# A change to a kernel

A Trainium2 kernel in raw Bass. Each change is traced through the code before it is run; then its result is given, and at the end why.

## The inputs

From the reference program:

~~~python
D_MODEL = 1024
BATCH = 1
SEQ = 256
DEPTH = 2
N_A_LAYERS = DEPTH // 2
N_B_LAYERS = DEPTH - N_A_LAYERS
D_FF = 2816
FFN_HALF = 0.5
EPS = 1e-6
MEM_TOKENS = 256
MEM_HEADS = 4
MEM_HEAD_DIM = 64
MEM_WIDTH = MEM_HEADS * MEM_HEAD_DIM
MIX_WIDTH = D_MODEL - MEM_WIDTH
CONV_CH = MIX_WIDTH
CONV_WIDTH = 3
MLA_HEADS = 6
QK_NOPE_DIM = 128
QK_ROPE_DIM = 64
QK_HEAD_DIM = QK_NOPE_DIM + QK_ROPE_DIM
V_HEAD_DIM = 128
Q_LORA_RANK = 384
KV_LORA_RANK = 256
ROPE_THETA = 10000.0
Q_BLOCK = 128
MEM_LEN = 256
D_RG = 1024
RG_BLOCKS = 4
RG_BLOCK = D_RG // RG_BLOCKS
RG_C = 8.0
CONV_W = 4
D_ML = 1024
ML_HEADS = 4
ML_HEAD_DIM = D_ML // ML_HEADS
ML_CHUNK = 128
D_XA = 1024
XA_HEADS = 4
XA_HEAD_DIM = D_XA // XA_HEADS
N_BRANCH = 3
N_IN = 2 * D_RG + 2 * D_ML + 2 * ML_HEADS + D_XA + N_BRANCH * D_MODEL
D_FF_2 = 3584
N_EXPERTS = 8
TOP_K = 2
MOE_BLOCK = 128
N_DENSE = (DEPTH + 1) // 2
N_MOE = DEPTH // 2
_drawn_inputs = setup_inputs
def setup_inputs(seed=0):
    out = dict(first_inputs(seed))
    for name, value in second_inputs(seed + 1).items():
        if name != "x":
            out[name + "_2"] = value
    return out
def setup_inputs(seed=0):
    import zlib
    import numpy as np
    out = dict(_drawn_inputs(seed))
    spreads = {}
    factors = {'mem_norm_g': 8.0,
     'g_mem_q': 8.0,
     'g_mem_k': 8.0,
     'g_q_lora': 8.0,
     'g_q_nope': 8.0,
     'g_q_rope': 8.0,
     'kv_norm_g': 6.234,
     'g_ckv': 7.4,
     'g_k_nope': 8.0,
     'g_k_rope': 8.0,
     'conv_rg_b_2': 182.032,
     'rg_b_a_2': 200.0,
     'rg_b_x_2': 200.0,
     'conv_ml_b_2': 11.475,
     'ml_b_i_2': 64.0,
     'ml_norm_g_2': 23.34,
     'mem_norm_g_2': 8.0,
     'b_merge_2': 3.699,
     'router_b_2': 39.36,
     'conv_rg_w_2': 22.352,
     'rg_w_a_2': 64.0,
     'rg_w_x_2': 64.0,
     'rg_lambda_2': 64.0,
     'norm_ffn_g_2': 8.0,
     'w_br_rg_2': 8.0}
    for name, (base, spread) in spreads.items():
        noise = np.random.default_rng([zlib.crc32(name.encode()), seed]).standard_normal(out[name].shape)
        drawn = base * np.exp(spread * noise) if base else spread * noise
        out[name] = jnp.asarray(drawn.astype(out[name].dtype))
    for name, factor in factors.items():
        out[name] = (out[name] * factor).astype(out[name].dtype)
    return out
~~~

## The kernel

This version passes the check below. Parts that the changes do not touch are left out, as marked.

~~~python
from contextlib import ExitStack
import numpy as np
import concourse.bass as bass
from concourse import mybir
F32 = mybir.dt.float32
F32R = mybir.dt.float32r
I32 = mybir.dt.int32
ACT = mybir.ActivationFunctionType
ALU = mybir.AluOpType
AXX = mybir.AxisListType.X
PARTS = 128
TOK = 256
TT = TOK // PARTS
D = 1024
# ... lines 15 to 24 left out
HEADS, HD = 4, 256
EXPERTS = 8
SLOTS = 128
# ... lines 28 to 30 left out
BODY = 6
# ... lines 32 to 36 left out
def unit_plan():
# ... lines 38 to 50 left out
    start, at = {}, 0
    for name, n in plan:
        start[name] = at
        at += n
    return plan, start, at
# ... lines 56 to 70 left out
def param_plan():
    cols = [("norm_g", 6 * KT), ("mem_norm_g", 2 * KT), ("g_mem_q", 2), ("g_mem_k", 2), ("conv_w", 3 * CT),
# ... lines 73 to 76 left out
            ("b_merge", 2 * 3 * KT), ("norm_ffn_g", 2 * KT), ("final_g", KT), ("w_if", 2 * KT * 2 * HEADS),
            ("b_if", 4), ("router_w", KT * EXPERTS), ("router_b", EXPERTS)]
    at, out = 0, {}
    for name, n in cols:
        out[name] = (at, n)
        at += n
    return out, at
PARAM, PARAM_COLS = param_plan()
def const_plan():
    cols = [("ident", PARTS), ("ones", 256), ("blocks", PARTS), ("rot", PARTS), ("before", PARTS),
            ("slot", PARTS), ("causal", TT * TOK), ("causal_t", TT * TOK), ("pick", HEADS * TOK),
            ("inv_freq", 1), ("eps", 1)]
    at, out = 0, {}
    for name, n in cols:
        out[name] = (at, n)
        at += n
    return out, at
CONST, CONST_COLS = const_plan()
def constants():
    c = np.zeros((PARTS, CONST_COLS), np.float32)
    def put(name, a):
        at, n = CONST[name]
        c[:, at:at + n] = a.reshape(PARTS, n)
    p = np.arange(PARTS)
    put("ident", np.eye(PARTS))
# ... lines 102 to 111 left out
    put("slot", np.broadcast_to(p[None, :].astype(np.float32), (PARTS, PARTS)))
    own = p[:, None] + PARTS * np.arange(TT)[None, :]
# ... lines 114 to 116 left out
    pick = np.zeros((PARTS, HEADS, TOK), np.float32)
    for h in range(HEADS):
# ... lines 119 to 124 left out
    def add(self, name, n):
        self[name] = self.get(name, 0) + n
        return self[name]
    def now(self, name):
        return self.get(name, 0)
def two_blocks(nc, stream, experts, params, consts, positions, x_in, mem1, mem2, out):
    ctx = ExitStack()
    with ctx:
        def sb(name, shape, dt=F32):
            return ctx.enter_context(nc.sbuf_tensor(name, shape, dt))
        def sem(name):
            return ctx.enter_context(nc.semaphore(name))
        ring = sb("ring", [PARTS, RING, UNIT])
        half_hi = sb("half_hi", [PARTS, HALVES, HALF], F32R)
        half_lo = sb("half_lo", [PARTS, HALVES, HALF], F32R)
        h_hi = sb("h_hi", [PARTS, KT, TOK], F32R)
        h_lo = sb("h_lo", [PARTS, KT, TOK], F32R)
        hid_hi = sb("hid_hi", [PARTS, 2, 512], F32R)
        hid_lo = sb("hid_lo", [PARTS, 2, 512], F32R)
        kept = sb("kept", [PARTS, 7, KT * (TOK + 3)])
        with nc.sbuf_tensor("lent", [PARTS, 5, KT * (TOK + 3)], F32) as lent:
            pass
        expert_parts = sb("expert_parts", [PARTS, 2 * RING - 1, KT * (TOK + 3)], F32R)
        kept_pages, lent_pages = (0, 1, 2, 3, 6, 7, 8), (4, 5, 9, 10, 11)
        page_of = {i: kept[:, kept_pages.index(i), :] for i in kept_pages}
        page_of.update({i: lent[:, lent_pages.index(i), :] for i in lent_pages})
        par = sb("par", [PARTS, PARAM_COLS])
        con = sb("con", [PARTS, CONST_COLS])
        rs = sb("rs", [PARTS, 6 * TOK])
        sg = sb("sg", [PARTS, 2, 512])
        hid = sb("hid", [PARTS, 2, 512])
        at_s, at_p = hid[:, 0, :], hid[:, 1, :]
# ... lines 157 to 163 stand in the diff
        def page(i, tiles=KT, width=TOK):
            return page_of[i][:, 0:tiles * width].rearrange("p (k t) -> p k t", k=tiles)
        def padded(i, tiles, pad):
            return page_of[i][:, 0:tiles * (TOK + pad)].rearrange("p (k t) -> p k t", k=tiles)
        def P(name, i=0, n=1):
            at = PARAM[name][0] + i
            return par[:, at:at + n]
        def C(name, i=0, n=None):
            at, size = CONST[name]
            return con[:, at + i:at + i + (size if n is None else n)]
        X, H, SQ = page(0), page(1), page(2)
        ones = C("ones", 0, PARTS)
        pick = C("pick").rearrange("p (h t) -> p h t", h=HEADS)
# ... lines 177 to 192 left out
        sq_ready = sem("sq_ready")
# ... lines 194 to 221 left out
        w_ready = sem("w_ready")
        num_done = sem("num_done")
# ... lines 224 to 234 left out
        pick_ready = sem("pick_ready")
        gather_done = sem("gather_done")
        xs_ready = sem("xs_ready")
        gt_done = sem("gt_done")
        gt_ready = sem("gt_ready")
# ... lines 240 to 244 left out
        xs_hi_ready = sem("xs_hi_ready")
        ye_ready = sem("ye_ready")
        sc_out = sem("sc_out")
        moe_x = sem("moe_x")
# ... lines 249 to 254 left out
        def wait(eng, s, value):
            if type(value) is int and value <= 0:
# ... lines 257 to 261 left out
            def did(self, ins):
                ins.then_inc(self.s, 1)
                self.n = self.n + 1
# ... lines 265 to 268 left out
        def ffn_unit(u0, i):
            return u0 if type(i) is int and i == 0 else u0 + 3 * i - 1
# ... lines 271 to 279 left out
        def two(b):
            return b[:, :].rearrange("p (m t) -> p m t", m=2)
        def tokens(i, width):
            return page_of[i][:, 0:TT * width].rearrange("p (m c) -> p m c", m=TT)
# ... lines 284 to 303 left out
        x2 = tokens(3, D)
        onehot = page(7, 4, SLOTS)
        scat, ye = page(8, 1), page(6, 1, D)
        xs_hi, xs_lo = (h_hi[:, 4 * i:4 * i + 4, :].rearrange("p k t -> p (k t)").rearrange("p (k s) -> p k s", k=KT)
# ... lines 308 to 314 left out
        def _(sp):
# ... lines 316 to 318 left out
            for s in range(RING):
                sp.dma_start(ring[:, s, :], stream[s, :, :]).then_inc(unit_full[s], 16)
                if s == 1:
                    sp.dma_start(X, x_in).then_inc(loaded, 16)
            def reload(u, r=0):
# ... lines 324 to 327 left out
                at = u if type(r) is int else bass.ds(BODY * r + u, 1)
                sp.dma_start(ring[:, u % RING, :], stream[at, :, :]).then_inc(unit_full[u % RING], 16)
# ... lines 330 to 337 left out
            def expert_load(s, r, before=0):
                sp.wait_ge(moe_lo, 2 * BODY * r + 2 * (before + s - RING + 1))
                sp.dma_start(ring[:, s % RING, :], experts[s if type(r) is int else bass.ds(BODY * r + s, 1), :, :])\
# ... lines 341 to 346 left out
            with sp.Fori(1, EXPERTS * EXPERT_UNITS // BODY) as r:
# ... lines 348 to 350 left out
            passes = sp.value_load(cnt[0:1, 0:1], min_val=EXPERTS, max_val=2 * EXPERTS)
            with sp.If(passes > EXPERTS):
                with sp.Fori(0, EXPERTS * EXPERT_UNITS // BODY) as r:
                    for s in range(BODY):
                        expert_load(s, r, EXPERTS * EXPERT_UNITS)
# ... lines 356 to 359 left out
        def _(pool):
            pool.dma_start(angle[:, 0, :].bitcast(I32), positions).then_inc(pos_loaded, 16)
            def low(u, r=0):
                for s in range(2):
                    h = 2 * RANK[u] + s
                    pool.wait_ge(hi_ready, 2 * BODY * r + (h + 1))
                    nc.gpsimd.tensor_tensor(half_lo[:, h % HALVES, :], ring[:, u % RING, s * HALF:(s + 1) * HALF],
                                            half_hi[:, h % HALVES, :].bitcast(F32), ALU.subtract).then_inc(lo_ready, 1)
            def lows(name, n):
# ... lines 369 to 372 left out
                if loops:
                    with pool.Fori(0, loops) as r:
                        for s in range(BODY):
                            low(u0 + s, r)
                for u in range(u0 + BODY * loops, u0 + n):
                    low(u)
# ... lines 379 to 384 left out
        def _(pe):
            t = Tally()
            mm = nc.tensor.matmul
# ... lines 388 to 390 left out
            def half(u, s, r=0):
# ... lines 392 to 394 left out
            def products(dst, w_hi, w_lo, x_hi, x_lo, start, stop, shared=False):
                mm(dst, w_hi, x_hi, start=start, stop=False, skip_group_check=shared)
                mm(dst, w_hi, x_lo, start=False, stop=False, skip_group_check=shared)
                return mm(dst, w_lo, x_hi, start=False, stop=stop, skip_group_check=shared)
            def split_columns(b, u, r=0):
                for m in range(2):
                    w_hi, w_lo = half(u, m, r)
                    for k in range(KT):
                        cols = slice(k * PARTS, (k + 1) * PARTS)
# ... lines 404 to 406 left out
            def project(src, u0, n, token_major=False):
                p0 = t.add("bank", n) - n
                def one(u, p, r):
# ... lines 410 to 415 left out
                    for m in range(2):
                        for k in range(KT):
                            cols = w[:, k * 256:(k + 1) * 256]
                            if token_major:
                                last = mm(b[:, m * 256:m * 256 + 256], src[:, k, m * PARTS:(m + 1) * PARTS], cols,
                                          start=k == 0, stop=k == KT - 1)
                            else:
                                last = mm(b[:, m * 256:m * 256 + 256], cols[:, m * PARTS:(m + 1) * PARTS], src[:, k, :],
# ... lines 424 to 432 left out
            def norm(nk, gs, mat):
                pe.wait_ge(sq_ready, t.add("square", 1))
                t.add("norm", 1)
                for j in range(0, nk // gs, 2):
                    n = min(2, nk // gs - j)
                    wait(pe, rs_ready, t.now("rs"))
                    for s in range(n):
                        for k in range(gs):
                            last = mm(bank[3][:, s * 256:s * 256 + 256], mat, SQ[:, (j + s) * gs + k, :],
# ... lines 442 to 444 left out
            def stream_norm():
                wait(pe, rs_ready, t.now("rs"))
                for k in range(KT):
                    if k % 2 == 0:
                        pe.wait_ge(sq_ready, t.add("square", 1))
                    last = mm(bank[3][:, 0:TOK], ones, SQ[:, k, :], start=k == 0, stop=k == KT - 1)
# ... lines 451 to 458 left out
            def ffn(u0, nf):
# ... lines 460 to 463 left out
                def down(i, u, r=0):
                    pe.wait_ge(hid_ready, 2 * r + (h0 + i + 1))
                    for k in range(2):
                        w_hi, w_lo = half(u, k, r)
                        for m in range(KT):
                            cols = slice(m * PARTS, (m + 1) * PARTS)
# ... lines 470 to 486 left out
            def attention(heads, pieces, value, dv_tiles, dv, between=None):
                def scores(h):
# ... lines 489 to 491 left out
                    for q in range(TT):
                        ps = pieces(h)
                        for i, (a, c) in enumerate(ps):
                            last = mm(b[:, q * TOK:(q + 1) * TOK], a[:, q * PARTS:(q + 1) * PARTS], c,
                                      start=i == 0, stop=i == len(ps) - 1)
                    last.then_inc(sc_done, 1)
                def values(h):
# ... lines 499 to 501 left out
                    for q in range(TT):
                        for m in range(TT):
                            last = nc.tensor.transpose(bank[6][:, m * TOK + q * PARTS:m * TOK + (q + 1) * PARTS],
                                                       at_p[:, q * TOK + m * PARTS:q * TOK + (m + 1) * PARTS], C("ident"))
# ... lines 506 to 508 left out
                    for j in range(dv_tiles):
                        lo = 64 * (h % 2) if dv == 64 else 0
                        for m in range(TT):
                            last = mm(bank[7][lo:lo + dv, j * TOK:(j + 1) * TOK], value(h, j, m),
                                      at_t[:, m * TOK:(m + 1) * TOK], start=m == 0, stop=m == TT - 1)
# ... lines 514 to 522 left out
            def rope(src, tiles):
                for i in range(tiles):
                    wait(pe, rope_read, t.now("rope"))
                    mm(bank[3][:, 0:TOK], C("rot"), src[:, i, :], start=True, stop=True).then_inc(rope_done, 1)
                    t.add("rope", 1)
            def quad(src, u, kt, width, tiles):
                w = unit(u)
                wait(pe, quad_read, t.now("quad"))
                for m in range(tiles):
                    for k in range(kt):
                        last = mm(bank[4 + m // 2][:, (m % 2) * TOK:(m % 2 + 1) * TOK],
# ... lines 534 to 537 left out
            def mem_kv(l):
# ... lines 539 to 542 left out
                norm(2, 1, C("blocks"))
# ... lines 544 to 555 left out
            norm(2, 1, C("blocks"))
# ... lines 557 to 568 left out
            for k in range(KT):
                last = mm(bank[p % 3][:, 0:TOK], w[:, k * PARTS:(k + 1) * PARTS], H[:, k, :], start=k == 0, stop=k == KT - 1)
            last.then_inc(unit_done, 1)
            norm(KVT, KVT, ones)
            norm(1, 1, C("blocks"))
# ... lines 574 to 578 left out
            for m in range(TT):
                for s in range(2):
                    for k in range(KVT):
                        last = mm(bank[4 + 2 * m + s][:, 0:384], c_kv[:, k, m * PARTS:(m + 1) * PARTS],
# ... lines 583 to 591 left out
            norm(2, 1, C("blocks"))
# ... lines 593 to 597 left out
            norm(3, 1, C("blocks"))
# ... lines 599 to 609 left out
            for l in range(2):
# ... lines 611 to 615 left out
                wif = P("w_if", l * KT * 2 * HEADS, KT * 2 * HEADS).rearrange("p (k c) -> p k c", k=KT)
                for s in range(2):
                    for k in range(KT):
                        last = mm(bank[4][0:HEADS, s * TOK:(s + 1) * TOK], wif[:, k, s * HEADS:(s + 1) * HEADS], H[:, k, :],
# ... lines 620 to 624 left out
                attention(HEADS, lambda h: [(xq[:, 2 * h + i, :], xk[:, 2 * h + i, :]) for i in range(2)],
# ... lines 626 to 628 left out
                def block_diagonal(src, u):
                    w = unit(u)
                    pe.wait_ge(quad_read, t.now("quad"))
                    for g in range(4):
                        for m in range(2):
                            for k in range(2):
                                last = mm(bank[4 + g][:, m * TOK:(m + 1) * TOK],
# ... lines 636 to 647 left out
                pe.wait_ge(silu_ready, l + 1)
                block_diagonal(ml_c, START[f"wq{l}"])
                block_diagonal(ml_c, START[f"wk{l}"])
                w = unit(START[f"wv{l}"])
                pe.wait_ge(quad_read, t.now("quad"))
                for m in range(TT):
                    for g in range(4):
                        for k in range(2):
                            last = mm(bank[4 + 2 * m + g // 2][:, (g % 2) * 256:(g % 2 + 1) * 256],
                                      mu[:, 2 * g + k, 3 + m * PARTS:3 + (m + 1) * PARTS],
                                      w[:, (2 * g + k) * 256:(2 * g + k + 1) * 256], start=k == 0, stop=k == 1)
# ... lines 659 to 666 stand in the diff
                           pick[0:HEADS, h, :], start=True, stop=False)
                        mm(bank[4][:, s * TOK:(s + 1) * TOK], pick[0:HEADS, h, 0:PARTS], rows[0:HEADS, 1, :],
                           start=False, stop=True)
                    for s in range(TT):
                        for k in range(2):
# ... lines 672 to 678 stand in the diff
                            mm(bank[6][:, j * TOK:(j + 1) * TOK], ml_v[:, s, h * HD + j * PARTS:h * HD + (j + 1) * PARTS],
                               at_t[:, s * TOK:(s + 1) * TOK], start=s == 0, stop=s == TT - 1)
                    for s in range(TT):
# ... lines 682 to 687 stand in the diff
                pe.wait_ge(merged_ready, l + 1)
                project(merged, START[f"wo{l}"], 4)
                if l == 0:
                    x_norm_split()
                    ffn(START["ffn2"], D_FF2 // 256)
                else:
                    x_norm()
            for u in range(START["pad"], DENSE_UNITS):
                w = unit(u)
                mm(bank[0][:, 0:4], w[:, 0:PARTS], w[:, 0:4], start=True, stop=True).then_inc(unit_done, 1)
            for k in range(0, KT, 2):
                wait(pe, xt_ready, k // 2 - 1)
                for m in range(TT):
                    for s in range(2):
                        last = nc.tensor.transpose(bank[4 + k // 2 % 2][:, (2 * m + s) * PARTS:(2 * m + s + 1) * PARTS],
                                                   H[:, k + s, m * PARTS:(m + 1) * PARTS], C("ident"))
                last.then_inc(xt_done, 1)
            rw = P("router_w", 0, KT * EXPERTS).rearrange("p (k e) -> p k e", k=KT)
            for m in range(TT):
                for k in range(KT):
                    last = mm(bank[6][:, m * EXPERTS:(m + 1) * EXPERTS], H[:, k, m * PARTS:(m + 1) * PARTS], rw[:, k, :],
                              start=k == 0, stop=k == KT - 1)
            last.then_inc(route_done, 1)
            pe.wait_ge(sel_ready, 1)
            chosen = rt[:, 2, :]
            mm(bank[7][:, 0:8], C("before"), chosen[:, 0:8], start=True, stop=True)
            mm(bank[7][:, 8:16], C("before"), chosen[:, 8:16], start=True, stop=False)
            mm(bank[7][:, 8:16], ones, chosen[:, 0:8], start=False, stop=True)
            mm(bank[7][:, 16:24], ones, chosen[:, 0:8], start=True, stop=False)
# ... lines 717 to 722 stand in the diff
                    return w_hi[u % RING], w_lo[u % RING]
                def columns(u, b, c=0):
                    for k in range(KT):
                        if k % 2 == 0:
                            hi, lo = expert_half(u + k // 4, k // 2 % 2, c)
                        cols = slice((k % 4) * CHUNK, (k % 4 + 1) * CHUNK)
                        last = products(b[:, :], xs_hi[:, k, :], xs_lo[:, k, :], hi[:, cols], lo[:, cols], k == 0, k == KT - 1)
                        if k % 4 == 3:
                            last.then_inc(unit_done, 1)
                def turn(i, c=0):
                    pe.wait_ge(moe_hid, NCHUNK * n + 2 * c + (i + 1))
                    for s in range(4):
                        last = nc.tensor.transpose(bank[4][:, s * SLOTS:(s + 1) * SLOTS],
                                                   hid[:, i % 2, s * PARTS:(s + 1) * PARTS], C("ident"))
                    last.then_inc(ht_done, 1)
                def down(i, u, c=0):
                    pe.wait_ge(ht_ready, NCHUNK * n + 2 * c + (i + 1))
                    for k in range(4):
                        hi, lo = expert_half(u + k // 2, k % 2, c)
                        rows_k = slice(k * SLOTS, (k + 1) * SLOTS)
                        for s in range(2):
                            cols = slice((k % 2) * D + s * 512, (k % 2) * D + (s + 1) * 512)
                            last = products(bank[5 + s][:, :], hT_hi[:, i % 2, rows_k], hT_lo[:, i % 2, rows_k],
# ... lines 746 to 770 stand in the diff
                        columns(10 + 6 * s, bank[2 * s], c)
                        turn(1 + s, c)
                        columns(12 + 6 * s, bank[2 * s + 1], c)
                        down(1 + s, 14 + 6 * s, c)
                columns(34, bank[0])
                turn(5)
# ... lines 777 to 789 stand in the diff
        @block.scalar
        def _(act):
            t = Tally()
            steps = Steps(act, act_step)
            def norm(src, nk, gs, dim, stream=None, before=0):
                if stream:
                    for j in range(4):
                        wait(act, stream, before + (j + 1))
                        nc.scalar.activation(SQ[:, 2 * j:2 * j + 2, :], X[:, 2 * j:2 * j + 2, :], ACT.Square).then_inc(sq_ready, 1)
                else:
                    nc.scalar.activation(SQ[:, 0:nk, :], src[:, 0:nk, :], ACT.Square).then_inc(sq_ready, 1)
                wait(act, normed, t.add("norm", 1) - 1)
                for j in range(0, nk // gs, 2):
                    n = min(2, nk // gs - j)
                    act.wait_ge(ss_ready, t.add("rs", 1))
                    nc.scalar.activation(rs[:, j * TOK:(j + n) * TOK], bank[3][:, 0:n * TOK], ACT.Sqrt,
                                         bias=C("eps"), scale=1.0 / dim).then_inc(rs_ready, 1)
# ... lines 807 to 823 left out
            def x_norm_split(u0):
                norm(X, KT, KT, D, stream=x_ready, before=4 * t.now("x") - 4)
# ... lines 826 to 851 left out
            def attention(heads, between=None):
                for h in range(heads):
                    n = t.add("head", 1)
                    act.wait_ge(s_ready, n)
                    for q in range(TT):
# ... lines 857 to 864 left out
            def x_norm():
                norm(X, KT, KT, D, stream=x_ready, before=4 * t.now("x") - 4)
# ... lines 867 to 922 left out
            def read_out(u, j, dst, func, bias=None, stage=None):
                p = t.add("bank", 1) - 1
                def work():
                    if bias is None:
                        last = nc.scalar.activation(dst[:, 2 * j:2 * j + 2, :], two(bank[p % 3]), func)
# ... lines 928 to 932 left out
                if stage is None:
# ... lines 934 to 937 left out
            for l in range(2):
# ... lines 939 to 943 left out
                for j in range(4):
                    p = t.add("bank", 1) - 1
                    act.wait_ge(unit_done, START[f"kv{l}"] + 4 + j + 1)
                    nc.scalar.activation(xv[:, :, j * 256:(j + 1) * 256], two(bank[p % 3]), ACT.Copy).then_inc(bank_read[p % 3], 1)
                x_norm_split(START[f"xq{l}"])
                act.wait_ge(abs_ready, 2 + l)
                nc.scalar.activation(rows[0:HEADS, 5, :], rows[0:HEADS, 5, :], ACT.Exp, scale=-1.0).then_inc(exp_ready, 1)
# ... lines 951 to 961 left out
                attention(HEADS, lambda h: read_out(START[f"gr{l}"], h, gr, ACT.Sigmoid,
# ... lines 963 to 987 left out
                    read_out(START[f"mo{l}"], j, mo, ACT.Sigmoid, stage=stage)
                for j in range(4):
                    read_out(START[f"gm{l}"], j, gml, ACT.Sigmoid, lambda i: P("b_merge", (l * 3 + 1) * KT + i), stage)
                for w_, dst, scale in (("wq", ml_q, 1.0), ("wk", ml_k, HD ** -0.5)):
                    act.wait_ge(unit_done, START[f"{w_}{l}"] + 1)
                    for g in range(4):
                        last = nc.scalar.activation(dst[:, 2 * g:2 * g + 2, :], two(bank[4 + g]), ACT.Copy, scale=scale)
                    last.then_inc(quad_read, 1)
                    t.add("quad", 1)
                act.wait_ge(unit_done, START[f"wv{l}"] + 1)
                for g in range(4):
# ... lines 999 to 1009 stand in the diff
                t.add("bank", 8)
                t.add("x", 1)
                if l == 0:
                    x_norm_split(START["ffn2"])
                    ffn_x(START["ffn2"], D_FF2 // 256)
                else:
                    x_norm()
            act.wait_ge(lg_ready, 1)
            for m in range(TT):
                last = nc.scalar.activation(rt[:, 3, m * 8:m * 8 + 8], rt[:, 0, m * 8:m * 8 + 8], ACT.Exp,
                                            bias=rt[:, 4, m:m + 1])
            last.then_inc(lge_ready, 1)
            act.wait_ge(cnt_ready, 1)
            passes = act.value_load(cnt[0:1, 0:1], min_val=EXPERTS, max_val=2 * EXPERTS)
# ... lines 1024 to 1056 left out
            norm(X, KT, KT, D, stream=moe_x, before=4 * passes)
        @block.vector
        def _(dve):
# ... lines 1060 to 1062 left out
            def did(ins):
                steps.did(ins)
                steps.wait()
            def tick(s, n=1, at=0):
                v.memset(mark[:, at:at + 1], 0.0).then_inc(s, n)
            def norm(src, nk, gs, g, dst, signal=normed, split=False):
# ... lines 1069 to 1079 left out
                if split:
                    n = t.add("split", 1)
                    for i in range(2):
                        dve.wait_ge(h_hi_ready, 2 * n - 1 + i)
                        last = v.tensor_tensor(h_lo[:, 4 * i:4 * i + 4, :], H[:, 4 * i:4 * i + 4, :],
                                               h_hi[:, 4 * i:4 * i + 4, :].bitcast(F32), ALU.subtract)
                    last.then_inc(h_split, 1)
            def x_norm(name, i, split=True):
                norm(X, KT, KT, lambda k: P(name, i * KT + k), H, split=split)
            def ffn(u0, nf, scale):
                h0 = t.now("hid")
                def hidden(i, odd):
# ... lines 1092 to 1097 left out
                    v.tensor_tensor(hid_lo[:, odd, :], hid[:, odd, :], hid_hi[:, odd, :].bitcast(F32), ALU.subtract)\
# ... lines 1099 to 1102 left out
                for j in range(4):
                    v.scalar_tensor_tensor(X[:, 2 * j:2 * j + 2, :], two(bank[4 + j]), scale,
                                           X[:, 2 * j:2 * j + 2, :], ALU.mult, ALU.add).then_inc(x_ready, 1)
                t.add("x", 1)
            def attention(heads, scale, mask, put, early=None, between=None):
                def score(h):
# ... lines 1109 to 1112 left out
                    if mask is None:
# ... lines 1114 to 1116 left out
                    v.tensor_reduce(small[:, 0:2], at_s[:, :].rearrange("p (q k) -> p q k", q=TT), AXX, ALU.max,
# ... lines 1118 to 1121 left out
                for h in range(heads):
# ... lines 1123 to 1125 left out
                    for q in range(TT):
# ... lines 1127 to 1135 left out
            def read_out(u, j, dst, signal=True):
                p = t.add("bank", 1) - 1
                dve.wait_ge(unit_done, u + j + 1)
                v.tensor_copy(dst[:, 2 * j:2 * j + 2, :], two(bank[p % 3])).then_inc(bank_read[p % 3], 1)
            def add_x(u):
                for j in range(4):
                    p = t.add("bank", 1) - 1
                    dve.wait_ge(unit_done, u + j + 1)
                    v.tensor_tensor(X[:, 2 * j:2 * j + 2, :], two(bank[p % 3]), X[:, 2 * j:2 * j + 2, :], ALU.add)\
                     .then_inc(bank_read[p % 3], 1)
                    tick(x_ready, at=j)
                t.add("x", 1)
            def convolve(src, tiles, taps, w, b, dst):
                did(v.memset(src[:, :, 0:taps - 1], 0.0))
                for tap in range(taps):
                    for i in range(tiles):
                        x_ = src[:, i, tap:tap + TOK]
                        if tap == 0 and b is None:
# ... lines 1154 to 1174 left out
            did(v.tensor_scalar(ang, ang, C("inv_freq"), None, ALU.mult))
# ... lines 1176 to 1219 left out
            for j in range(3):
                p = t.add("bank", 1) - 1
                dve.wait_ge(unit_done, u + 4 + j + 1)
                v.tensor_tensor(conv_u[:, 2 * j:2 * j + 2, 2:], two(bank[p % 3]), gate_c[:, 2 * j:2 * j + 2, :],
# ... lines 1224 to 1227 left out
            def gate_b(j):
                if j < 3:
                    q = t.add("bank", 1) - 1
                    dve.wait_ge(unit_done, u + 7 + j + 1)
                    v.tensor_tensor(Y[:, 2 * j:2 * j + 2, :], two(bank[q % 3]), conv_y[:, 2 * j:2 * j + 2, :],
# ... lines 1233 to 1247 left out
            for j in range(3):
                last = v.tensor_copy(k_nope[:, 2 * j:2 * j + 2, :], two(bank[4 + j]))
            last.then_inc(quad_read, 1)
            dve.wait_ge(unit_done, START["uv"] + 1)
            for m in range(TT):
# ... lines 1253 to 1281 left out
            attention(MLA_HEADS, (NOPE + ROPE) ** -0.5, C("causal"),
# ... lines 1283 to 1295 left out
            for l in range(2):
# ... lines 1297 to 1299 left out
                row = lambda i: rows[0:HEADS, i, :]
                dve.wait_ge(gates_done, l + 1)
                for s in range(2):
                    did(v.tensor_scalar(row(3 + s), bank[4][0:HEADS, s * TOK:(s + 1) * TOK],
                                        P("b_if", 2 * l + s)[0:HEADS, :], None, ALU.add))
# ... lines 1305 to 1309 left out
                one = C("ones")[0:HEADS, 0:TOK]
                did(v.tensor_tensor_scan(row(5), one, row(4), 0.0, ALU.mult, ALU.add))
                did(v.tensor_tensor(row(0), row(3), row(5), ALU.subtract))
# ... lines 1313 to 1317 left out
                def put(h):
                    return v.tensor_copy(yx[:, 2 * h:2 * h + 2, :], two(bank[7]))
                attention(HEADS, HD ** -0.5, None, put)
# ... lines 1321 to 1334 left out
                for j in range(4):
                    p = t.add("bank", 1) - 1
                    dve.wait_ge(unit_done, START[f"brx{l}"] + j + 1)
                    v.tensor_tensor(merged[:, 2 * j:2 * j + 2, :], two(bank[p % 3]), gx[:, 2 * j:2 * j + 2, :],
                                    ALU.mult).then_inc(bank_read[p % 3], 1)
                wait_read(dve, p1 + 7)
                convolve(mu, KT, 4, lambda tap, i: P("conv_ml_w", (l * 4 + tap) * KT + i),
                         lambda i: P("conv_ml_b", l * KT + i), ml_c).then_inc(mix_in, 1)
                def gated(name, gate):
                    for j in range(4):
                        p = t.add("bank", 1) - 1
                        dve.wait_ge(unit_done, START[f"{name}{l}"] + j + 1)
                        v.tensor_tensor(at_s[:, :], two(bank[p % 3]).rearrange("p m t -> p (m t)"),
                                        gate[:, 2 * j:2 * j + 2, :].rearrange("p m t -> p (m t)"), ALU.mult)\
                         .then_inc(bank_read[p % 3], 1)
                        wait_read(dve, p)
                        did(v.tensor_tensor(merged[:, 2 * j:2 * j + 2, :], merged[:, 2 * j:2 * j + 2, :],
# ... lines 1352 to 1364 stand in the diff
                    did(v.reciprocal(rs[:, 0:TOK], rs[:, 0:TOK]))
                    for j in range(2):
                        last = v.tensor_tensor(ml_h[:, 2 * h + j, :], bank[6][:, j * TOK:(j + 1) * TOK], rs[:, 0:TOK], ALU.mult)
                    last.then_inc(so_ready, 1)
                t.add("quad", 3)
                dve.wait_ge(so_ready, t.now("ml"))
                v.tensor_tensor(ml_h[:, :, :], ml_h[:, :, :], mo[:, :, :], ALU.mult).then_inc(ml_ready, 1)
                norm(ml_h, KT, 2, lambda k: P("ml_norm_g", l * KT + k), ml_y)
                gated("brm", gml)
                tick(merged_ready)
                add_x(START[f"wo{l}"])
# ... lines 1376 to 1378 left out
            for k in range(0, KT, 2):
                dve.wait_ge(xt_done, k // 2 + 1)
                v.tensor_copy(x2[:, :, k * PARTS:(k + 2) * PARTS], two(bank[4 + k // 2 % 2])).then_inc(xt_ready, 1)
            lg, rank, chosen, ew, gate = rt[:, 0, :], rt[:, 1, :], rt[:, 2, :], rt[:, 3, :], rt[:, 6, :]
            dve.wait_ge(route_done, 1)
            for m in range(TT):
                last = v.tensor_tensor(lg[:, m * 8:m * 8 + 8], bank[6][:, m * 8:m * 8 + 8], P("router_b", 0, EXPERTS), ALU.add)
            did(last)
            v.tensor_reduce(rt[:, 4, 0:2], lg.rearrange("p (m e) -> p m e", m=TT), AXX, ALU.max, negate=True)\
             .then_inc(lg_ready, 1)
            did(v.memset(rank, 0.0))
            for e in range(EXPERTS):
                for m in range(TT):
                    for lo, hi, op in ((0, e + 1, ALU.is_lt), (e + 1, EXPERTS, ALU.is_le)):
                        if lo < hi:
                            ins = v.scalar_tensor_tensor(rank[:, m * 8 + lo:m * 8 + hi], lg[:, m * 8 + lo:m * 8 + hi],
                                                         lg[:, m * 8 + e:m * 8 + e + 1], rank[:, m * 8 + lo:m * 8 + hi], op, ALU.add)
                did(ins)
            v.tensor_scalar(chosen, rank, 1.5, None, ALU.is_lt).then_inc(sel_ready, 1)
            dve.wait_ge(sel_ready, 1)
            dve.wait_ge(lge_ready, 1)
# ... lines 1400 to 1406 stand in the diff
            did(last)
            dve.wait_ge(pos_done, 1)
            did(v.scalar_tensor_tensor(rank, bank[7][:, 0:16], 1.0, chosen, ALU.add, ALU.mult))
            for m in range(TT):
                for r in range(2):
                    last = v.tensor_scalar(pm[:, m, 8 * r:8 * r + 8], rank[:, m * 8:m * 8 + 8], -1.0 - r * SLOTS, None, ALU.add)
            did(last)
            did(v.tensor_reduce(rt[:, 4, 2:3], bank[7][:, 16:24], AXX, ALU.max))
            did(v.tensor_scalar(rt[:, 4, 3:4], rt[:, 4, 2:3], SLOTS + 0.5, float(EXPERTS), ALU.is_gt, ALU.mult))
            v.tensor_scalar(cnt[0:1, 0:1], rt[0:1, 4, 3:4], float(EXPERTS), None, ALU.add).then_inc(cnt_ready, 1)
# ... lines 1417 to 1442 stand in the diff
                    v.tensor_tensor(hid[:, i % 2, :], sg[:, i % 2, :], bank[2 * (i % 2) + 1][:, :], ALU.mult).then_inc(moe_hid, 1)
                def turned(i, c=0):
                    dve.wait_ge(ht_hi_ready, NCHUNK * n + 2 * c + (i + 1))
                    v.tensor_tensor(hT_lo[:, i % 2, :], bank[4][:, :], hT_hi[:, i % 2, :].bitcast(F32), ALU.subtract)\
                     .then_inc(ht_ready, 1)
                def chunk(i, c=0):
                    for k in range(4):
                        low(6 * i - 2 + k, c)
                    turned(i - 1, c)
                    for k in range(4, 6):
                        low(6 * i - 2 + k, c)
                    hidden(i, c)
                for u in range(2, 6):
                    low(u)
                hidden(0)
                for u in range(6, 8):
                    low(u)
                turned(0)
                for u in range(8, 10):
                    low(u)
                hidden(1)
                with dve.Fori(0, 2) as c:
                    for s in range(2):
                        chunk(2 + s, c)
                chunk(6)
# ... lines 1468 to 1480 stand in the diff
    return w.reshape(k // PARTS, PARTS, m // 256, 256).transpose(2, 1, 0, 3).reshape(-1, PARTS, UNIT)
def _halves(w):
    k, m = w.shape
    return w.reshape(KT, PARTS, m // 256, 2, PARTS).transpose(2, 1, 3, 0, 4).reshape(-1, PARTS, UNIT)
def _rows(w):
    f, m = w.shape
    return w.reshape(f // 256, 2, PARTS, m).transpose(0, 2, 1, 3).reshape(-1, PARTS, UNIT)
def _padded(w):
    k, m = w.shape
    a = np.zeros((1, PARTS, UNIT), np.float32)
    a[0, :, :k // PARTS * m] = w.reshape(k // PARTS, PARTS, m).transpose(1, 0, 2).reshape(PARTS, -1)
# ... lines 1492 to 1511 left out
def kernel(**inputs):
# ... lines 1513 to 1552 left out
    experts = np.concatenate([_expert(a["moe_w1_2"][0, e], a["moe_w3_2"][0, e], a["moe_w2_2"][0, e]) for e in range(EXPERTS)])
    par = np.zeros((PARTS, PARAM_COLS), np.float32)
    def put(name, x):
        at, n = PARAM[name]
        par[:, at:at + n] = x
# ... lines 1558 to 1569 left out
    at = PARAM["b_if"][0]
    for l in range(2):
        par[:HEADS, at + 2 * l] = a["ml_b_i_2"][l]
        par[:HEADS, at + 2 * l + 1] = a["ml_b_f_2"][l]
    put("router_w", a["router_w_2"][0].reshape(KT, PARTS, EXPERTS).transpose(1, 0, 2).reshape(PARTS, -1))
    put("router_b", np.broadcast_to(a["router_b_2"][0], (PARTS, EXPERTS)))
# ... lines 1576 to 1585 left out
    got = r.results[0]["out"]
    return got.transpose(2, 1, 0).reshape(1, TOK, D)
~~~

## The check

Each version is built for the chip and then run in the instruction-level simulator with its race detector on. The run must end, and the outputs must be finite and agree with the reference within bounds. A version can fail by a data race, a semaphore race, a deadlock, NaN or inf, wrong values, a read of memory that it has not written, or a refusal by the build. The simulator fills memory that was never written with NaN and refuses most reads of bytes that still belong to an earlier tile.

## Change 1, to the kernel above

~~~diff
--- before.py
+++ after.py
@@ -157,7 +157,8 @@
         at_t = sb("at_t", [PARTS, 512])
         small = sb("small", [PARTS, 6])
         lamt = sb("lamt", [PARTS, 7, 2 * KT])
-        rt = sb("rt", [PARTS, 11, 2 * EXPERTS])
+        rt = sb("rt", [PARTS, 7, 2 * EXPERTS])
+        picks = sb("picks", [PARTS, 2 * TT, 2 * EXPERTS + 1])
         mark = sb("mark", [1, 4])
         cnt = sb("cnt", [1, 1], I32)
         bank = [ctx.enter_context(nc.psum_tensor(f"bank{i}", [PARTS, 512], F32)) for i in range(8)]
@@ -659,8 +660,7 @@
                 last.then_inc(unit_done, 1)
                 pe.wait_ge(quad_read, t.add("quad", 1))
                 pe.wait_ge(rows_ready, l + 1)
-                for h in range(HEADS):
-                    n = t.add("ml", 1)
+                def ml_scores(h, n):
                     wait(pe, w_ready, n - 1)
                     for s in range(TT):
                         mm(bank[4][:, s * TOK:(s + 1) * TOK], rows[0:HEADS, 0, s * PARTS:(s + 1) * PARTS],
@@ -672,7 +672,7 @@
                             last = mm(bank[5][:, s * TOK:(s + 1) * TOK], ml_k[:, 2 * h + k, s * PARTS:(s + 1) * PARTS],
                                       ml_q[:, 2 * h + k, :], start=k == 0, stop=k == 1)
                     last.then_inc(ml_done, 1)
-                    pe.wait_ge(w_ready, n)
+                def ml_sums(h, n):
                     wait(pe, so_ready, n - 1)
                     for j in range(2):
                         for s in range(TT):
@@ -682,6 +682,13 @@
                         mm(bank[7][:, 0:TOK], ones, at_t[:, s * TOK:(s + 1) * TOK], start=s == 0, stop=s == TT - 1)
                     mm(bank[7][:, TOK:2 * TOK], pick[0:HEADS, h, 0:PARTS], rows[0:HEADS, 2, :],
                        start=True, stop=True).then_inc(num_done, 1)
+                n = t.add("ml", HEADS) - HEADS + 1
+                ml_scores(0, n)
+                for h in range(HEADS):
+                    pe.wait_ge(w_ready, n + h)
+                    if h + 1 < HEADS:
+                        ml_scores(h + 1, n + h + 1)
+                    ml_sums(h, n + h)
                 norm(KT, 2, ones)
                 wait_normed()
                 project(ml_y, START[f"brm{l}"], 4)
@@ -717,6 +724,21 @@
             mm(bank[7][:, 16:24], ones, chosen[:, 8:16], start=False, stop=True).then_inc(pos_done, 1)
             pe.wait_ge(cnt_ready, 1)
             passes = pe.value_load(cnt[0:1, 0:1], min_val=EXPERTS, max_val=2 * EXPERTS)
+            def gather(n, ahead):
+                pe.wait_ge(pick_ready, n + (ahead + 1))
+                for half in range(2):
+                    for k in range(4):
+                        for m in range(TT):
+                            last = mm(bank[2 + half][:, k * SLOTS:(k + 1) * SLOTS],
+                                      x2[:, m, (4 * half + k) * PARTS:(4 * half + k + 1) * PARTS],
+                                      onehot[:, m, :], start=m == 0, stop=m == TT - 1)
+                    last.then_inc(gather_done, 1)
+                for m in range(TT):
+                    last = nc.tensor.transpose(bank[7][:, m * PARTS:(m + 1) * PARTS], onehot[:, 2 + m, :], C("ident"))
+                last.then_inc(gt_done, 1)
+            pe.wait_ge(moe_x, 4)
+            gather(0, 0)
+            pe.wait_ge(xs_ready, 2)
             with pe.Fori(0, passes) as n:
                 def expert_half(u, s, c):
                     pe.wait_ge(moe_lo, 2 * EXPERT_UNITS * n + 24 * c + (2 * u + s + 1))
@@ -746,25 +768,12 @@
                                             hi[:, cols], lo[:, cols], i == 0 and k == 0, i == NCHUNK - 1 and k == 3)
                         if k % 2:
                             last.then_inc(unit_done, 1)
-                pe.wait_ge(moe_x, 4 * n + 4)
-                pe.wait_ge(pick_ready, n + 1)
-                for half in range(2):
-                    b = bank[7 if half == 0 else 4]
-                    for k in range(4):
-                        for m in range(TT):
-                            last = mm(b[:, k * SLOTS:(k + 1) * SLOTS], x2[:, m, (4 * half + k) * PARTS:(4 * half + k + 1) * PARTS],
-                                      onehot[:, m, :], start=m == 0, stop=m == TT - 1)
-                    last.then_inc(gather_done, 1)
-                for m in range(TT):
-                    last = nc.tensor.transpose(bank[5][:, m * PARTS:(m + 1) * PARTS], onehot[:, 2 + m, :], C("ident"))
-                last.then_inc(gt_done, 1)
-                pe.wait_ge(xs_ready, 2 * n + 2)
                 columns(0, bank[0])
                 columns(2, bank[1])
+                pe.wait_ge(moe_x, 4 * n + 4)
                 columns(4, bank[2])
                 turn(0)
                 columns(6, bank[3])
-                pe.wait_ge(gt_ready, n + 1)
                 down(0, 8)
                 with pe.Fori(0, 2) as c:
                     for s in range(2):
@@ -777,13 +786,16 @@
                 columns(36, bank[1])
                 down(5, 38)
                 turn(6)
+                pe.wait_ge(gt_ready, n + 1)
+                gather(n, 1)
                 down(6, 40)
+                pe.wait_ge(xs_ready, 2 * n + 4)
                 pe.wait_ge(ye_ready, n + 1)
                 for j in range(4):
-                    if j:
-                        pe.wait_ge(moe_x, 4 * n + (j + 4))
+                    if j >= 2:
+                        pe.wait_ge(moe_x, 4 * n + (4 + j - 1))
                     for m in range(2):
-                        last = mm(bank[7][:, m * TOK:(m + 1) * TOK], ye[:, 0, (2 * j + m) * PARTS:(2 * j + m + 1) * PARTS],
+                        last = mm(bank[2 + j % 2][:, m * TOK:(m + 1) * TOK], ye[:, 0, (2 * j + m) * PARTS:(2 * j + m + 1) * PARTS],
                                   scat[:, 0, :], start=True, stop=True)
                     last.then_inc(sc_out, 1)
             stream_norm()
@@ -999,11 +1011,15 @@
                     last = nc.scalar.activation(ml_v[:, g // 2, (g % 2) * 512:(g % 2 + 1) * 512], bank[4 + g][:, :], ACT.Copy)
                 last.then_inc(quad_read, 1)
                 t.add("quad", 1)
-                for h in range(HEADS):
-                    n = t.add("ml", 1)
+                def weights(n):
                     act.wait_ge(wi_ready, n)
                     nc.scalar.activation(at_p[:, :], at_s[:, :], ACT.Exp).then_inc(we_ready, 1)
-                    act.wait_ge(num_done, n)
+                n = t.add("ml", HEADS) - HEADS + 1
+                weights(n)
+                for h in range(HEADS):
+                    if h + 1 < HEADS:
+                        weights(n + h + 1)
+                    act.wait_ge(num_done, n + h)
                     nc.scalar.activation(sg[:, 0, 0:TOK], bank[7][:, TOK:2 * TOK], ACT.Exp).then_inc(floor_ready, 1)
                 act.wait_ge(ml_ready, l + 1)
                 norm(ml_h, KT, 2, HD)
@@ -1352,13 +1368,18 @@
                                             at_s[:, :].rearrange("p (m t) -> p m t", m=2), ALU.add))
                 gated("brr", gr)
                 t.add("bank", 8)
-                for h in range(HEADS):
-                    n = t.add("ml", 1)
+                def exponents(n):
                     dve.wait_ge(ml_done, n)
                     v.scalar_tensor_tensor(at_s[:, :], bank[4][:, :], 0.0, C("causal_t"), ALU.min, ALU.add)\
                      .then_inc(wi_ready, 1)
+                n0 = t.add("ml", HEADS) - HEADS + 1
+                exponents(n0)
+                for h in range(HEADS):
+                    n = n0 + h
                     dve.wait_ge(we_ready, n)
                     v.tensor_tensor(at_t[:, :], at_p[:, :], bank[5][:, :], ALU.mult).then_inc(w_ready, 1)
+                    if h + 1 < HEADS:
+                        exponents(n + 1)
                     dve.wait_ge(floor_ready, n)
                     did(v.tensor_tensor(rs[:, 0:TOK], bank[7][:, 0:TOK], sg[:, 0, 0:TOK], ALU.max))
                     did(v.scalar_tensor_tensor(rs[:, 0:TOK], bank[7][:, 0:TOK], -1.0, rs[:, 0:TOK], ALU.mult, ALU.max))
@@ -1400,7 +1421,8 @@
             did(v.tensor_tensor(ew, ew, chosen, ALU.mult))
             did(v.tensor_reduce(rt[:, 5, 0:2], ew.rearrange("p (m e) -> p m e", m=TT), AXX, ALU.add))
             did(v.reciprocal(rt[:, 5, 0:2], rt[:, 5, 0:2]))
-            pm, gg = rt[:, 7:9, :], rt[:, 9:11, :]
+            did(v.memset(picks[:, :, 2 * EXPERTS:], -1.0))
+            pm, gg = picks[:, 0:TT, :], picks[:, TT:2 * TT, :]
             for m in range(TT):
                 for r in range(2):
                     last = v.tensor_scalar(gg[:, m, 8 * r:8 * r + 8], ew[:, m * 8:m * 8 + 8], rt[:, 5, m:m + 1], None, ALU.mult)
@@ -1417,26 +1439,32 @@
             dve.wait_ge(cnt_ready, 1)
             passes = dve.value_load(cnt[0:1, 0:1], min_val=EXPERTS, max_val=2 * EXPERTS)
             tick(moe_x, 4)
+            def choose(n, ahead):
+                at = slice(0, 1) if type(n) is int else bass.ds(n + ahead, 1)
+                for m in range(TT):
+                    v.tensor_scalar(onehot[:, m, :], C("slot"), pm[:, m, at], None, ALU.is_equal)
+                    last = v.tensor_scalar(onehot[:, 2 + m, :], C("slot"), pm[:, m, at], gg[:, m, at], ALU.is_equal, ALU.mult)
+                last.then_inc(pick_ready, 1)
+            def gathered(n, ahead):
+                for half in range(2):
+                    dve.wait_ge(gather_done, 2 * n + (2 * ahead + half + 1))
+                    got, part = bank[2 + half][:, :].rearrange("p (k s) -> p k s", k=4), slice(4 * half, 4 * half + 4)
+                    v.tensor_copy(xs_hi[:, part, :], got).then_inc(xs_hi_ready, 1)
+                    dve.wait_ge(xs_hi_ready, 2 * n + (2 * ahead + half + 1))
+                    v.tensor_tensor(xs_lo[:, part, :], got, xs_hi[:, part, :].bitcast(F32), ALU.subtract).then_inc(xs_ready, 1)
+            choose(0, 0)
+            gathered(0, 0)
             with dve.Fori(0, passes) as n:
-                for m in range(TT):
-                    slot_of, gate_of = pm[:, m, bass.ds(n, 1)], gg[:, m, bass.ds(n, 1)]
-                    v.tensor_scalar(onehot[:, m, :], C("slot"), slot_of, None, ALU.is_equal)
-                    last = v.tensor_scalar(onehot[:, 2 + m, :], C("slot"), slot_of, gate_of, ALU.is_equal, ALU.mult)
-                last.then_inc(pick_ready, 1)
                 def low(u, c=0):
                     for s in range(2):
                         dve.wait_ge(moe_hi, 2 * EXPERT_UNITS * n + 24 * c + (2 * u + s + 1))
                         v.tensor_tensor(w_lo[u % RING][:, s * HALF:(s + 1) * HALF], ring[:, u % RING, s * HALF:(s + 1) * HALF],
                                         w_hi[u % RING][:, s * HALF:(s + 1) * HALF].bitcast(F32), ALU.subtract).then_inc(moe_lo, 1)
-                for half in range(2):
-                    low(half)
-                    dve.wait_ge(gather_done, 2 * n + (half + 1))
-                    got, part = bank[7 if half == 0 else 4][:, :].rearrange("p (k s) -> p k s", k=4), slice(4 * half, 4 * half + 4)
-                    v.tensor_copy(xs_hi[:, part, :], got).then_inc(xs_hi_ready, 1)
-                    dve.wait_ge(xs_hi_ready, 2 * n + (half + 1))
-                    v.tensor_tensor(xs_lo[:, part, :], got, xs_hi[:, part, :].bitcast(F32), ALU.subtract).then_inc(xs_ready, 1)
+                low(0)
+                low(1)
                 dve.wait_ge(gt_done, n + 1)
-                v.tensor_copy(scat[:, 0, :], bank[5][:, 0:TOK]).then_inc(gt_ready, 1)
+                v.tensor_copy(scat[:, 0, :], bank[7][:, 0:TOK]).then_inc(gt_ready, 1)
+                choose(n, 1)
                 def hidden(i, c=0):
                     dve.wait_ge(moe_sg, NCHUNK * n + 2 * c + (i + 1))
                     dve.wait_ge(unit_done, EXPERT_UNITS * n + 12 * c + (EU0 + (4 if i == 0 else 6 * i + 2)))
@@ -1468,13 +1496,15 @@
                 low(40)
                 low(41)
                 turned(6)
+                gathered(n, 1)
                 dve.wait_ge(unit_done, EXPERT_UNITS * n + (EU0 + EXPERT_UNITS))
                 for s in range(2):
                     last = v.tensor_copy(ye[:, 0, s * 512:(s + 1) * 512], bank[5 + s][:, :])
                 last.then_inc(ye_ready, 1)
                 for j in range(4):
                     dve.wait_ge(sc_out, 4 * n + (j + 1))
-                    v.tensor_tensor(X[:, 2 * j:2 * j + 2, :], two(bank[7]), X[:, 2 * j:2 * j + 2, :], ALU.add).then_inc(moe_x, 1)
+                    v.tensor_tensor(X[:, 2 * j:2 * j + 2, :], two(bank[2 + j % 2]), X[:, 2 * j:2 * j + 2, :], ALU.add)\
+                     .then_inc(moe_x, 1)
             norm(X, KT, KT, lambda k: P("final_g", k), H, final_ready)
 def _columns(w):
     k, m = w.shape
~~~

### Trace

1. Diff, hunk by hunk.
- `rt` goes from 11 to 7 rows; new `picks` is [128, 4, 17].
- PE ml loop: split into `ml_scores` (banks 4, 5) and `ml_sums` (banks 6, 7), with scores one head ahead.
- PE MoE: `gather` (banks 2, 3 and 7) is called once before the loop, then late in each pass for the next one.
- PE pass body: the old gather (banks 7, 4, 5) goes; the `moe_x` wait moves after `columns(2, ...)`; the `gt_ready` wait moves after `turn(6)`; scatter products move from bank 7 to `bank[2 + j % 2]`.
- ACT ml loop: `weights` runs one head ahead.
- DVE ml loop: `exponents` runs one head ahead.
- DVE routing: `pm`, `gg` live in `picks`, whose last column is set to -1.
- DVE MoE: `choose` and `gathered` run before the loop and one pass ahead; `scat` is copied from bank 7; adds read `bank[2 + j % 2]`.

2. Space and indices. Per partition `rt` loses 4·16·4 = 256 bytes and `picks` adds 4·17·4 = 272, a growth of 16 bytes; the full total cannot be formed. `rt` rows used in the printed lines are 0 to 6, so 7 rows suffice. `bass.ds(n + ahead, 1)` reaches column 16 when passes is 16. Does anyone write it first? `did(v.memset(picks[:, :, 2 * EXPERTS:], -1.0))` does, and -1 matches no slot. With passes 8 the last index is 8, a written column.

3. ml loop, l = 0, n = 1. PE issues scores 1; DVE waits `ml_done` 1 and writes `at_s`; ACT writes `at_p` and raises `we_ready` 1; DVE writes `at_t` and raises `w_ready` 1. PE then issues scores 2 into banks 4 and 5. Could those overwrite unread data? The DVE read of bank 4 precedes the multiply on a strict FIFO queue, with `we_ready` between, and the multiply that reads bank 5 raises `w_ready` itself. Both reads are finished.

4. Buffers shared across heads. `exponents(2)` overwrites `at_s` after `we_ready` 1, so the ACT read is over. `weights(2)` overwrites `at_p` after `wi_ready` 2, raised behind the multiply that read it. `at_t` for head 2 is written only after DVE passed `floor_ready` 1, which follows `num_done` 1, the end of sums 1. `sg` and bank 7 for head 2 need `wait(pe, so_ready, n - 1)`, here 1, raised after the reads of head 1. Every one of these reuses has a wait.

5. Does the ml pipeline block? PE order is scores 1, wait w1, scores 2, sums 1, wait w2, and so on to sums 4. DVE order is exponents 1, multiply 1, exponents 2, floor 1. ACT order is weights 1, weights 2, floor 1. Scores 2 depends on w1 only, so each party advances. At the last head no scores or exponents are added. For l = 1 the count starts at 5 and `so_ready` is needed at 4, its value by then.

6. First gather. `choose(0, 0)` raises `pick_ready` to 1 and PE waits for 1. Bank 7 held routing counts; DVE read them before `cnt_ready`, which PE waits on. `gathered(0, 0)` waits `gather_done` 1 and 2 and raises `xs_ready` to 2, which PE waits for.

7. Pass counts. In pass n, DVE waits `gt_done` n + 1: the first gather gives 1 and each pass one more. The copy gives `gt_ready` n + 1. `choose(n, 1)` rewrites `onehot` after that `gt_done`, when the transposes and earlier gather matmuls have read it; `pick_ready` becomes n + 2, as `gather(n, 1)` needs. `gather_done` is awaited at 2n + 3 and 2n + 4, and `xs_ready` at 2n + 4: 4 for n = 0, 18 for n = 7. These agree.

8. Banks 2 and 3 inside a pass. Their last chunk is 5; `turn(5)` waits for `moe_hid` 7n + 6, so the DVE read of bank 3 is over, and it waited on `moe_sg`. The ACT lines are left out. `gather(n, 1)` comes after `turn(6)`. PE waits `xs_ready` 2n + 4 before scattering into bank 2, so `gathered` has read both. `xs_hi` is rewritten only after the gather, behind `columns(36, ...)` on PE.

9. Scatter. j = 0 writes bank 2, j = 1 bank 3; j = 2 waits `moe_x` 4n + 5, j = 3 waits 4n + 6, so the add two steps back has finished. In the next pass `columns(4, bank[2])` follows `pe.wait_ge(moe_x, 4 * n + 4)`, which with n advanced means all four adds. Inside the loop, the reuse is closed.

10. After the last pass, who protects bank 3? PE goes directly from the scatter to `stream_norm()`. That waits on the old `rs_ready` count and on `sq_ready`, then issues `mm(bank[3][:, 0:TOK], ones, SQ[:, k, :], start=k == 0, ...)`. Bank 3 now also carries the j = 1 and j = 3 scatter products; it did not before, as they used bank 7.

11. With passes = 8, n = 7. ACT runs `norm(X, ..., stream=moe_x, before=4 * passes)`, so its first square waits for `moe_x` 33. The initial tick gives 4, seven passes bring 32, and the add for j = 0 makes 33. The first `sq_ready` of this norm therefore needs only the j = 0 add and the ACT square.

12. PE's scatter for j = 3 has waited for `moe_x` 34, the adds for 0 and 1. It writes bank 3 and raises `sc_out` to 32. DVE then has the j = 3 add still to do, reading `two(bank[3])`, perhaps behind the j = 2 add. PE meanwhile meets `sq_ready` for k = 0 from the j = 0 square, and writes columns 0 to 255 of bank 3 with `start=True`. Only the k = 6 wait depends on the j = 3 add, through `moe_x` 36; matmuls k = 0 to 5 do not.

13. Is another wait hidden between them? The body of `stream_norm` up to its first matmul is printed, and the call follows the scatter loop directly. Nothing there names `moe_x` 36. The Trainium skill says a TensorE write and a VectorE read in one bank and quadrant at once are a PSUM collision. Besides the collision, the j = 3 product can be lost from X.

14. Ranking: the deadlock and count checks closed. The unordered access is PE's write of bank 3 in the final norm against DVE's last add. No wait orders the pair on any schedule, and the j = 0 square can easily be done by then. Altered values could follow, but the race comes first. The forecast is a data race in bank 3 at the end of the MoE section.

Verdict before the run: it fails with a data race (chance of passing: 5 in 100).

### Result

The version failed with a data race.

~~~text
PsumBankConflict: PSUM bank conflict (core 0): DVE READ(bank3) and the earlier PE WRITE(bank3) both use PSUM bank 3, partitions 0-31, and nothing orders them: the earlier instruction is PE instruction #18303 and engine DVE is only synchronized with PE instructions through #18302.
Prior Instruction I-11968 :  PE Matmult wait:S[sq_ready]>=61 out=[dt.float32@bank3_set:[[512, 128], [1, 256]]] in=[dt.float32@kept_set+4144:[[14504, 128], [1, 256]], dt.float32@con_set+128:[[2946, 128], [1, 128]]] start_tensor_calc=True stop_tensor_calc=False tile_size=(128, 128) tile_position=(0, 0) 
Current Instruction I-16245 : DVE TensorTensor wait:S[sc_out]>=R[DVE_tmp_16242] out=[dt.float32@kept_set+1536:[[14504, 128], [1, 512]]] in=[dt.float32@bank3_set:[[512, 128], [1, 512]], dt.float32@kept_set+1536:[[14504, 128], [1, 512]]] op=AluOpType.add  update:S[moe_x]++1
~~~

## Trying a fix

Steps 10 to 14 found this fault. PE #18303, waiting `sq_ready` 61, writes `bank3` from `kept_set+4144`, the k = 0 square; the DVE add at `kept_set+1536` is j = 3. A repair can make PE wait for the last `moe_x` before `stream_norm()`.

~~~diff
--- before.py
+++ after.py
@@ -799,4 +799,5 @@
                                   scat[:, 0, :], start=True, stop=True)
                     last.then_inc(sc_out, 1)
+            pe.wait_ge(moe_x, 4 * passes + 4)
             stream_norm()
         @block.scalar
~~~

The initial tick gives `moe_x` 4 and each pass adds 4, so the count ends at 4 * passes + 4, raised by the j = 3 add after its read of bank 3. DVE reaches it on `sc_out` alone, already issued, so no cycle forms. ACT squares need only `moe_x`. Risks are the use of `passes` after PE's loop, which ACT's printed norm call resembles, and a fault hidden in the final norm. Chance of passing: 93 in 100.

The patched version passed the check.

The run confirms that the patched version passes the check with the wait in place; it was not run on a chip. The patch cures the fault. It gives up one overlap: the matmuls of the final `stream_norm()` for k = 0 to 5 no longer start while DVE's later adds remain. Another place to mend is the bank of the odd products, on PE's product line and DVE's add line together.

## Why change 1 failed

The rule is that accesses by two engines to one PSUM bank in the same 32-partition quadrant must be ordered. Before the change the scatter products went to bank 7, which the final norm leaves alone, so its streamed waits were enough.

On a chip the Trainium skill's PSUM page says that the hardware neither arbitrates nor stalls but raises `PSUM_COLLISION`; the j = 3 product can also be overwritten there.

The trace in hindsight. The forecast was right. Steps 10 to 12 decided it, and they hold: bank 3 now carries j = 1 and j = 3, the first square needs `moe_x` 33, and PE's j = 3 scatter needs only 34. Recounted, `moe_x` is 4 + 28 = 32 before the last of 8 passes, and the j = 3 add brings it to 36.

Step 8 left the ACT lines behind `moe_sg` unread. The patched version keeps the ml pipeline, `picks`, the one-ahead gather and banks 2 and 3 for the scatter, so its pass supports steps 2 to 9 in the simulator, for the number of passes that the check's inputs give.

To carry over. When products move to another PSUM bank inside a loop, check the first user of that bank after the loop as well: a streamed wait met by the first of several adds does not cover the last add's read.
